# A change to a kernel

A Trainium2 kernel in Tile. Each change is traced through the code before it is run; then its result is given, and at the end why.

## The inputs

From the reference program:

~~~python
D_MODEL = 1024
BATCH = 1
SEQ = 1024
DEPTH = 1
PLE_DIM = 256
EPS = 1e-6
A_HEAD_DIM = 128
A_HEADS = (D_MODEL // 2) // A_HEAD_DIM
A_DIM = A_HEADS * A_HEAD_DIM
QKV_CONV_WIDTH = 4
CHUNK = 64
POOL_WINDOWS = (2, 4, 8, 16)
POOL_GROUPS = len(POOL_WINDOWS)
POOL_DIM = D_MODEL // 4
POOL_GROUP_DIM = POOL_DIM // POOL_GROUPS
CONV_HEADS = 4
CONV_DIM = D_MODEL // 4
CONV_WIDTH = 3
D_MIX = A_DIM + POOL_DIM + CONV_DIM
IN_SIZES = (A_DIM, A_DIM, A_DIM, A_DIM, A_HEADS, A_HEADS, POOL_DIM, CONV_DIM, CONV_DIM, CONV_DIM)
D_IN = sum(IN_SIZES)
D_FF = -(-8 * D_MODEL // (3 * 256)) * 256
kernel_name = 'hybrid_parallel_deltanet_pool_shortconv'
_drawn_inputs = setup_inputs
def setup_inputs(seed: int = 0) -> dict:
    key = jax.random.key(seed)
    ks = jax.random.split(key, 24)
    f32 = jnp.float32
    nrm = lambda k, shape, scale: jax.random.normal(k, shape, f32) * scale
    dt = jnp.exp(jax.random.uniform(ks[5], (DEPTH, A_HEADS), f32, np.log(1e-3), np.log(1e-1)))
    return {
        'x': nrm(ks[0], (BATCH, SEQ, D_MODEL), 1.0),
        'p': nrm(ks[1], (DEPTH, BATCH, SEQ, PLE_DIM), 1.0),
        'norm1_g': 1.0 + nrm(ks[2], (DEPTH, D_MODEL), 0.02),
        'w_in': nrm(ks[3], (DEPTH, D_MODEL, D_IN), D_MODEL ** -0.5),
        'conv_qkv': nrm(ks[4], (DEPTH, QKV_CONV_WIDTH, 3 * A_DIM), QKV_CONV_WIDTH ** -0.5),
        'a_log': jnp.log(jax.random.uniform(ks[6], (DEPTH, A_HEADS), f32, 1.0, 16.0)),
        'dt_bias': jnp.log(jnp.expm1(dt)),
        'onorm_g': 1.0 + nrm(ks[7], (DEPTH, A_HEAD_DIM), 0.02),
        'pool_w': nrm(ks[8], (DEPTH, POOL_GROUPS, POOL_GROUP_DIM, POOL_GROUP_DIM), POOL_GROUP_DIM ** -0.5),
        'pool_scale': 1.0 + nrm(ks[9], (DEPTH, POOL_DIM), 0.02),
        'sconv_w': nrm(ks[10], (DEPTH, CONV_WIDTH, CONV_DIM), CONV_WIDTH ** -0.5),
        'w_out': nrm(ks[11], (DEPTH, D_MIX, D_MODEL), D_MIX ** -0.5),
        'norm2_g': 1.0 + nrm(ks[12], (DEPTH, D_MODEL), 0.02),
        'w_gate': nrm(ks[13], (DEPTH, D_MODEL, D_FF), D_MODEL ** -0.5),
        'w_up': nrm(ks[14], (DEPTH, D_MODEL, D_FF), D_MODEL ** -0.5),
        'w_down': nrm(ks[15], (DEPTH, D_FF, D_MODEL), D_FF ** -0.5),
        'ple_proj': nrm(ks[16], (DEPTH, PLE_DIM, D_MODEL), PLE_DIM ** -0.5),
        'ple_gate': nrm(ks[17], (DEPTH, D_MODEL, D_MODEL), D_MODEL ** -0.5),
        'final_g': 1.0 + nrm(ks[18], (D_MODEL,), 0.02),
    }
def setup_inputs(seed=0):
    import zlib
    import numpy as np
    out = dict(_drawn_inputs(seed))
    spreads = {}
    factors = {'norm1_g': 2.87,
     'onorm_g': 89.114,
     'pool_scale': 95.486,
     'norm2_g': 14.799,
     'final_g': 24.422,
     'ple_gate': 23.8,
     'p': 8.0,
     'ple_proj': 8.0}
    for name, (base, spread) in spreads.items():
        noise = np.random.default_rng([zlib.crc32(name.encode()), seed]).standard_normal(out[name].shape)
        drawn = base * np.exp(spread * noise) if base else spread * noise
        out[name] = __import__('jax').numpy.asarray(drawn.astype(out[name].dtype))
    for name, factor in factors.items():
        out[name] = (out[name] * factor).astype(out[name].dtype)
    return out
~~~

## The kernel

This version passes the check below. Parts that the changes do not touch are left out, as marked.

~~~python
import heapq
from contextlib import ExitStack
import concourse.bass as bass
import concourse.tile as tile
from concourse import mybir
from concourse.masks import make_identity
from concourse._compat import with_exitstack
F32 = mybir.dt.float32
F32R = mybir.dt.float32r
AF = mybir.ActivationFunctionType
ALU = mybir.AluOpType
PSUM = bass.MemoryType.PSUM
DRAM = bass.MemoryType.DRAM
P = 128
S = 1024
HALF = 512
D = 1024
KT = 8
NH = 4
NT = 8
NFF = 22
EPS = 1e-6
V_N1, V_N2, V_FG, V_TAP, V_STAP, V_PS, V_ON = 0, 8, 16, 24, 72, 78, 80
V_IWIN, V_ICNT, V_ALOG, V_DT = 81, 83, 115, 119
NV = 123
T_R, T_F, T_T, T_32, T_64 = 0.216, 0.223, 0.115, 0.045, 0.1
class Flow:
    def __init__(self):
# ... lines 29 to 42 stand in the diff
    def step(self):
        _, _, gen = heapq.heappop(self.due)
        self.chain = self.now
        w = next(gen, None)
        if w is None:
            return
        if isinstance(w, tuple):
            ev, delay = w
        elif isinstance(w, Event):
            ev, delay = w, 0.0
        else:
            ev, delay = None, w
        if ev is not None and not ev.done:
            ev.waiting.append((gen, delay))
        else:
            self.spawn(gen, max(delay, ev.at + delay - self.now if ev is not None else 0.0))
    def tick(self, cost):
        self.now = self.chain = self.now + cost
        while self.due and self.due[0][0] <= self.now:
            self.step()
    def until(self, *events):
        while not all(e.done for e in events):
            self.now = max(self.now, self.due[0][0])
            self.step()
# ... lines 67 to 91 left out
class Event:
    def __init__(self, flow, count=1):
        self.flow, self.count, self.done, self.at, self.waiting = flow, count, False, 0.0, []
    def set(self, delay=0.0):
        self.count -= 1
        self.at = max(self.at, self.flow.now + delay)
        if self.count == 0:
            self.done = True
            for gen, d in self.waiting:
                self.flow.spawn(gen, self.at - self.flow.now + d)
class Slots:
# ... lines 103 to 116 stand in the diff
    tc: tile.TileContext,
    xT: bass.AP,
    pT: bass.AP,
# ... lines 120 to 130 left out
):
# ... lines 132 to 134 left out
    fl = Flow()
    vec, act, pool = Engine(fl, nc.vector, "vec"), Engine(fl, nc.scalar, "act"), Engine(fl, nc.gpsimd, "pool")
    const = ctx.enter_context(tc.tile_pool(name="const", bufs=1))
    stg = ctx.enter_context(tc.tile_pool(name="stg", bufs=2))
    psA = ctx.enter_context(tc.tile_pool(name="psA", bufs=3, space=PSUM))
    psB = ctx.enter_context(tc.tile_pool(name="psB", bufs=5, space=PSUM))
    scr = ctx.enter_context(tc.tile_pool(name="scr", bufs=1, space=DRAM))
    gen = ctx.enter_context(tc.tile_pool(name="gen", bufs=49))
    ldx = ctx.enter_context(tc.tile_pool(name="ldx", bufs=1))
    uid = [0]
    def nm(s):
        uid[0] += 1
        return f"{s}_{uid[0]}"
    def unit(dtype=F32, shape=(P, HALF)):
        return gen.tile(list(shape), dtype, tag="u", name=nm("u"))
    def load(src, tag, pool_, shape=(P, HALF)):
# ... lines 151 to 160 stand in the diff
        return ap.rearrange("p (t c) -> p t c", c=P)
    def half(hf):
        return slice(hf * HALF, (hf + 1) * HALF)
    vt = const.tile([P, NV], F32, name="vt")
    ident = const.tile([P, P], F32, name="ident")
    make_identity(nc, ident)
    ones = const.tile([P, P], F32, name="ones")
# ... lines 168 to 171 left out
    mhalf = const.tile([P, 8], F32, name="mhalf")
    pool.memset(mhalf, -0.5)
    def split(raw, hi, lo):
        act.copy(out=hi, in_=raw)
        vec.tensor_tensor(out=lo, in0=raw, in1=hi.bitcast(F32), op=ALU.subtract)
    def split_unit(raw, u=unit):
        hi, lo = u(F32R), u(F32R)
        split(raw, hi, lo)
        return hi, lo
    def w_tiles(hp=None, th="wh", tl="wl"):
        hp = hp or stg
        return (hp.tile([P, KT, P], F32R, tag=th, name=nm(th)),
                hp.tile([P, KT, P], F32R, tag=tl, name=nm(tl)))
    class Weights:
        def __init__(self, srcs):
            self.srcs, self.raw, self.running, self.ready = list(srcs), [], [], []
        def fetch(self):
            if self.srcs and len(self.raw) < 2:
                src, kind = self.srcs.pop(0)
                raw = stg.tile([P, KT, P], F32, tag="wr", name=nm("wr"))
                sync.dma_start(out=raw, in_=src)
                self.raw.append((raw, kind))
# ... lines 194 to 201 left out
        def prepare(self, n=1):
            for _ in range(n):
                if self.raw:
                    self.running.append(self.split_next())
                    fl.spawn(self.running[-1])
        def next(self):
            while not self.ready:
                for _ in self.running.pop(0):
                    pass
            self.running = [g for g in self.running if g.gi_frame is not None]
            return self.ready.pop(0)
    def mm(out, lhsT, rhs, start, stop):
        pe.matmul(out=out, lhsT=lhsT, rhs=rhs, start=start, stop=stop)
    def products(out, terms, quantum=6):
        n, c = len(terms), 0
        for i, (wh, wl, ah, al) in enumerate(terms):
            for lhsT, rhs in ((wh, ah), (wh, al), (wl, ah)):
# ... lines 219 to 273 stand in the diff
            k, hf = divmod(len(xq), 2)
# ... lines 275 to 364 stand in the diff
    egc = gce[:, 1, :].rearrange("p (t h) -> p t h", h=NH)
    gc_d = scr.tile([2, NT, NH, P], F32, name="gc_d")
# ... lines 367 to 387 stand in the diff
            return vt[:, o:o + NH].unsqueeze(1).broadcast_to([P, NT, NH])
        ya, yb, un, den, s2, pol, gg = (g32(n) for n in ("ya", "yb", "un", "den", "s2", "pol", "gg"))
        vec.tensor_tensor(out=ya, in0=abt[:, :, 0:4], in1=abt[:, :, 8:12], op=ALU.add)
        vec.tensor_tensor(out=yb, in0=abt[:, :, 4:8], in1=abt[:, :, 12:16], op=ALU.add)
        vec.tensor_tensor(out=ya, in0=ya, in1=rep(V_DT), op=ALU.add)
# ... lines 393 to 397 left out
        vec.tensor_scalar(out=den, in0=un, scalar1=2.0, scalar2=None, op0=ALU.add)
        vec.reciprocal(out=den, in_=den)
        vec.tensor_tensor(out=un, in0=un, in1=den, op=ALU.mult)
        vec.tensor_tensor(out=s2, in0=un, in1=un, op=ALU.mult)
        vec.tensor_scalar(out=pol, in0=s2, scalar1=1.0 / 17.0, scalar2=None, op0=ALU.mult)
        for n in (15, 13, 11, 9, 7, 5, 3):
            vec.scalar_tensor_tensor(out=pol, in0=pol, scalar=1.0 / n, in1=s2, op0=ALU.add, op1=ALU.mult)
        vec.scalar_tensor_tensor(out=pol, in0=pol, scalar=1.0, in1=un, op0=ALU.add, op1=ALU.mult)
        vec.tensor_scalar(out=ya, in0=ya, scalar1=0.0, scalar2=None, op0=ALU.max)
        vec.scalar_tensor_tensor(out=ya, in0=pol, scalar=2.0, in1=ya, op0=ALU.mult, op1=ALU.add)
        vec.scalar_tensor_tensor(out=gg, in0=ya, scalar=-1.0,
                                 in1=ea.unsqueeze(1).broadcast_to([P, NT, NH]),
                                 op0=ALU.mult, op1=ALU.mult)
        vec.tensor_scalar(out=beta, in0=beta, scalar1=1.0, scalar2=None, op0=ALU.add)
        vec.reciprocal(out=beta, in_=beta)
        yield fl.left()
        ps = bank(True)
# ... lines 415 to 419 left out
        vec.tensor_copy(out=gce[:, 0, :], in_=ps[:, 0:32])
        vec.tensor_copy(out=gl, in_=ps[:, 32:64])
        act.activation(out=gce[:, 1, :], in_=gce[:, 0, :], func=AF.Exp)
        vec.tensor_tensor(out=ekl.rearrange("p t h -> p (t h)"), in0=gl, in1=gce[:, 0, :], op=ALU.subtract)
# ... lines 424 to 426 left out
        ps = bank(True)
# ... lines 428 to 430 left out
        vec.tensor_copy(out=gcT, in_=ps[0:64, 0:P])
# ... lines 432 to 434 left out
        todo = [(h, hf) for h in range(NH) for hf in range(2)]
        for h, hf in todo:
# ... lines 437 to 440 left out
        for (h, hf), w in zip(todo, ws):
# ... lines 442 to 445 left out
            act.activation(out=w, in_=w, func=AF.Exp, scale=-1.0)
            act.dma_start(out=q4(w_d[h, hf]), in_=w)
# ... lines 448 to 462 stand in the diff
            yield fl.left()
            for i in range(1, 4):
                vec.scalar_tensor_tensor(out=a, in0=q4(t[:, i:i + HALF]),
# ... lines 466 to 471 stand in the diff
    def z_evac(h):
# ... lines 473 to 478 stand in the diff
            yield 0
        return evac
    def events(*shape):
        if len(shape) == 1:
            return [Event(fl) for _ in range(shape[0])]
        return [events(*shape[1:]) for _ in range(shape[0])]
    kq = [[None, None] for _ in range(NH)]
# ... lines 486 to 492 stand in the diff
    zs_d = scr.tile([NH, 2, P, HALF], F32, name="zs_d")
    U = small([P, 2, NT, P], "U")
    EA = small([64, 2, NT, 64], "EA")
# ... lines 496 to 506 left out
        ps = bank(True)
# ... lines 508 to 511 left out
    def k_prep(h, hf):
        yield gates_done
        yield k_ev[h][hf]
        sl = slice(hf * 4, hf * 4 + 4)
        ps = transposes(kq[h][hf][:, :, 0, :])
        sumsq(ps, h, 0, hf)
        kk_[h][hf] = unit(shape=(P, 4, P))
        vec.tensor_tensor(out=kk_[h][hf], in0=q4(ps), in1=bc(ekl[:, sl, h], P), op=ALU.mult)
        yield fl.left()
        rk = one.tile([P, 4], F32, tag="rk", bufs=3, name=nm("rk"))
        vec.tensor_scalar(out=rk, in0=ssk[:, h, 0, sl], scalar1=EPS, scalar2=None, op0=ALU.add)
# ... lines 523 to 527 left out
        vec.tensor_tensor(out=cfv[:, h, sl], in0=rk, in1=beta[:, sl, h], op=ALU.mult)
        vec.tensor_tensor(out=bt2[:, h, sl], in0=cfv[:, h, sl], in1=rk, op=ALU.mult)
        vec.scalar_tensor_tensor(out=cfr[:, h, sl], in0=bt2[:, h, sl], scalar=-1.0, in1=egc[:, sl, h],
                                 op0=ALU.mult, op1=ALU.mult)
# ... lines 532 to 537 stand in the diff
        fl.pe(4 * T_F)
        yield 0.3
# ... lines 540 to 547 left out
        ps = transposes(kq[h][hf][:, :, 1, :])
        sumsq(ps, h, 1, hf)
        q2_ev[h][hf].set(fl.left())
    def v_prep(h, hf):
        yield v_ev[h][hf]
        yield l_ev[h][hf]
        ps = transposes(vv[h][hf])
        vb[h][hf] = unit(shape=(P, 4, P))
        vec.tensor_tensor(out=vb[h][hf], in0=q4(ps), in1=bc(cfv[:, h, hf * 4:hf * 4 + 4], P),
                          op=ALU.mult)
# ... lines 558 to 563 stand in the diff
        for i in range(2):
            h = 2 * pr + i
# ... lines 566 to 594 left out
        act.copy(out=E.rearrange("p i t (x g) -> p (i t) g x", g=2), in_=Eg.rearrange("p g n x -> p n g x"))
# ... lines 596 to 603 left out
        for ps, b in ((xa, 0), (xb, 2)):
# ... lines 605 to 611 left out
        act.copy(out=X[0:32, :], in_=xa[0:32, :])
        act.copy(out=X[64:96, :], in_=xb[64:96, :])
        yield fl.left()
        ya_, yb_ = bank(True), bank(True)
        for ps, b in ((ya_, 0), (yb_, 2)):
# ... lines 617 to 645 left out
            yield 0.1
        for _ in range(3):
# ... lines 648 to 659 stand in the diff
        ps = bank(True)
        for t in range(4):
            mm(ps[:, t * P:(t + 1) * P], kq[h][hf][:, t, 0, :], kq[h][hf][:, t, 1, :], True, True)
        fl.pe(4 * T_F)
        yield 0.3
        at = unit(shape=(P, 4, P))
        vec.tensor_tensor(out=at, in0=q4(ps), in1=w, op=ALU.mult)
        pool.affine_select(out=at, in_=at, pattern=[[0, 4], [1, P]], compare_op=ALU.is_ge,
                           fill=0.0, base=0, channel_multiplier=-1)
        vec.tensor_tensor(out=kq[h][hf][:, :, 1, :], in0=kq[h][hf][:, :, 1, :], in1=er, op=ALU.mult)
# ... lines 670 to 751 left out
        sl = slice(hf * 4, hf * 4 + 4)
        m = one.tile([P, 4], F32, tag="om", bufs=4, name=nm("om"))
        vec.tensor_scalar(out=m, in0=ssk[:, h, 1, sl], scalar1=EPS, scalar2=EPS * P,
                          op0=ALU.add, op1=ALU.mult)
        vec.scalar_tensor_tensor(out=m, in0=osq[:, h, sl], scalar=1.0 / P, in1=m,
                                 op0=ALU.mult, op1=ALU.add)
        pool.tensor_tensor(out=of[:, h, sl], in0=m, in1=mhalf[:, 0:4], op=ALU.pow)
        yield fl.left()
        vec.tensor_tensor(out=vb[h][hf], in0=vb[h][hf], in1=bc(of[:, h, sl], P), op=ALU.mult)
        yield fl.left()
        ps = transposes(vb[h][hf])
        yield 0.2
        vec.scalar_tensor_tensor(out=z, in0=ps, scalar=vt[:, V_ON:V_ON + 1], in1=z,
                                 op0=ALU.mult, op1=ALU.mult)
# ... lines 766 to 781 left out
    def reload():
        for hf in range(2):
            yield in_done[hf]
            for k in (4, 5, 6, 0, 1):
                yield mx_ev[k][hf]
                yield from ldw_slots.take()
                t = load_wt(mx_d[k, hf])
# ... lines 789 to 808 stand in the diff
            act.activation(out=a, in_=t[:, 1:1 + HALF], func=AF.Copy, scale=vt[:, tap:tap + 1])
            prod[hf] = (t, a)
            yield fl.left()
            for i in range(1, 3):
                vec.scalar_tensor_tensor(out=a, in0=t[:, 1 + i:1 + i + HALF],
# ... lines 814 to 823 stand in the diff
    pool.memset(pw_sb, 0.0)
    for g in range(4):
        r = slice(64 * (g % 2), 64 * (g % 2) + 64)
        sync.dma_start(out=pw_sb[r, g // 2, r], in_=pool_w[g])
    HB = 16
    def pool_evac(c):
        xs = [None]
        n_ev = Event(fl, 2)
        def evac(ps, hf):
            if hf == 0:
# ... lines 834 to 839 stand in the diff
    def pool_rest(c, xs, n_ev):
        yield n_ev
# ... lines 842 to 845 left out
        vec.tensor_copy(out=sa[:, 0:1], in_=xs[:, 0:1])
        vec.tensor_tensor(out=sa[:, 1:], in0=xs[:, 1:], in1=xs[:, :S - 1], op=ALU.add)
# ... lines 848 to 858 left out
        first = one.tile([P, HB], F32, tag="plf", bufs=1, name=nm("plf"))
        vec.tensor_tensor(out=first, in0=sa[:, 0:HB], in1=vt[:, V_ICNT + c * HB:V_ICNT + (c + 1) * HB],
                          op=ALU.mult)
        vec.tensor_tensor(out=first, in0=first, in1=xs[:, 0:HB], op=ALU.subtract)
        vec.scalar_tensor_tensor(out=sa, in0=sa, scalar=vt[:, V_IWIN + c:V_IWIN + c + 1],
                                 in1=xs, op0=ALU.mult, op1=ALU.subtract)
        vec.tensor_copy(out=sa[:, 0:HB], in_=first)
        yield fl.left()
        for hf in range(2):
# ... lines 868 to 875 left out
    def mk_dst(kind, h):
        def dst(hf):
            if kind == "v":
                vv[h][hf] = unit(shape=(P, 4, P))
                return vv[h][hf]
            if kind == "k":
# ... lines 882 to 887 stand in the diff
            for kind, b0, ev in (("k", 4, k_ev), ("q", 0, q_ev)):
                blocks.append((b0 + h, conv_evac(V_TAP + (b0 + h) * 4, mk_dst(kind, h), ev[h]),
                               (kq_slots, kq_slots) if kind == "k" else ()))
        for h in (2 * pr, 2 * pr + 1):
            blocks.append((8 + h, conv_evac(V_TAP + (8 + h) * 4, mk_dst("v", h), v_ev[h]), ()))
        if pr == 0:
            for h in range(NH):
                blocks.append((12 + h, z_evac(h), ()))
    for c in range(2):
# ... lines 897 to 908 stand in the diff
            for f in (k_prep, q_prep, v_prep):
                fl.spawn(f(h, hf))
    for pr in range(2):
# ... lines 912 to 933 stand in the diff
        for hf in range(2):
            ps = gemm(w, hT[hf])
# ... lines 936 to 942 stand in the diff
    korder = (4, 5, 6, 0, 1, 7, 2, 3)
    ssq2 = [None, None]
    x1_ev = [Event(fl, KT), Event(fl, KT)]
    h2_ev = [Event(fl, KT), Event(fl, KT)]
    xl_ = []
    def xl_load(n):
        if n < 2 * KT:
            xl_.append(load(xT[n % KT, :, half(n // KT)], "ldx", ldx))
    def out_evac(ps, j, hf):
# ... lines 952 to 957 stand in the diff
            act.activation(out=ssq2[hf], in_=x, func=AF.Square)
        else:
            sq = unit()
            act.activation(out=sq, in_=x, func=AF.Square)
            yield fl.left()
            vec.tensor_tensor(out=ssq2[hf], in0=ssq2[hf], in1=sq, op=ALU.add)
# ... lines 964 to 975 stand in the diff
            yield fl.left()
    xl_load(0)
    for hf in range(2):
        fl.until(mix_done[hf])
        fl.spawn(norm2(hf))
        for j in range(KT):
            w = wts.next()
            wts.prepare()
# ... lines 984 to 991 stand in the diff
    x2_ev = [Event(fl, KT), Event(fl, KT)]
    def down_evac(ps, j, hf, last):
        vec.tensor_tensor(out=x1[hf][j], in0=ps, in1=x1[hf][j], op=ALU.add)
# ... lines 995 to 998 left out
    def down(group, last=False):
        for hf in range(2):
            for j in range(KT):
                ps = bank(True)
                products(ps, [(w[0][:, j, :], w[1][:, j, :]) + a[hf] for w, a in group])
# ... lines 1004 to 1014 stand in the diff
        ts_, a = [unit2(), unit2()], [None, None]
        for hf in range(2):
            fl.until(h2_ev[hf])
# ... lines 1018 to 1022 left out
        for hf in range(2):
            ps = gemm(wu, h2[hf])
            fl.spawn(ff_up(ps, ts_[hf], a, hf), 0.3)
            if hf == 0:
                wts.prepare(2)
        wdn = wts.next()
        if len(group) == 2:
# ... lines 1030 to 1077 stand in the diff
    a = {k: np.asarray(v) for k, v in inputs.items()}
    def c(v):
        return np.ascontiguousarray(v)
    def blocks(w):
# ... lines 1082 to 1085 left out
    w_in = a["w_in"][0]
    AD = 512
    main = np.concatenate([w_in[:, :4 * AD], w_in[:, 4 * AD + 8:]], axis=1)
    ab = w_in[:, 4 * AD:4 * AD + 8].reshape(KT, P, 8).transpose(1, 0, 2)
# ... lines 1090 to 1095 left out
    vecs = np.concatenate([
        cols(a["norm1_g"][0]), cols(a["norm2_g"][0]), cols(a["final_g"]), taps, staps,
        cols(a["pool_scale"][0]), cols(a["onorm_g"][0]), iwin, icnt,
        np.broadcast_to(a["a_log"][0], (P, NH)), np.broadcast_to(a["dt_bias"][0], (P, NH))], axis=1)
# ... lines 1100 to 1113 left out
def kernel(**inputs):
# ... lines 1115 to 1119 left out
    for name, arr in layout(inputs).items():
        arrays[f"in_{name}_dram"] = arr
        args.append(nc.dram_tensor(f"in_{name}_dram", arr.shape, mybir.dt.from_np(arr.dtype),
                                   kind="ExternalInput").ap())
    args.append(nc.dram_tensor("out_0_dram", (KT, P, S), F32, kind="ExternalOutput").ap())
# ... lines 1125 to 1129 left out
~~~

## The check

Each version is built for the chip and then run in the instruction-level simulator with its race detector on. The run must end, and the outputs must be finite and agree with the reference within bounds. A version can fail by a data race, a semaphore race, a deadlock, NaN or inf, wrong values, a read of memory that it has not written, or a refusal by the build. The simulator fills memory that was never written with NaN and refuses most reads of bytes that still belong to an earlier tile. Tile gives a tile its slot at its first write; tiles of one tag take their slots in the order in which the code first writes them, while other ready work may be reordered; a deadlock over slots is found when the kernel is built.

## Change 1, to the kernel above

~~~diff
--- before.py
+++ after.py
@@ -29,14 +29,14 @@
         self.now, self.seq, self.due, self.free, self.chain = 0.0, 0, [], {}, 0.0
     def left(self):
         return max(0.0, self.chain - self.now) + 0.15
+    def lag(self, name):
+        return max(0.0, self.free.get(name, 0.0) - self.now) + 0.05
     def pe(self, cost):
         self.now += cost
         self.chain = max(self.chain, self.now)
     def take(self, slots):
-        while slots.n == 0:
-            self.now = max(self.now, self.due[0][0])
-            self.step()
-        slots.n -= 1
+        for ev in slots.take():
+            self.until(ev)
     def spawn(self, gen, delay=0.0):
         self.seq += 1
         heapq.heappush(self.due, (self.now + delay, self.seq, gen))
@@ -103,14 +103,23 @@
     def __init__(self, flow, n):
         self.flow, self.n, self.queue = flow, n, []
     def take(self):
-        while self.n == 0:
+        if self.n == 0:
             self.queue.append(Event(self.flow))
             yield self.queue[-1]
-        self.n -= 1
+        else:
+            self.n -= 1
+    def after(self, n):
+        left = [n]
+        def used():
+            left[0] -= 1
+            if left[0] == 0:
+                self.give()
+        return used
     def give(self):
-        self.n += 1
         if self.queue:
             self.queue.pop(0).set()
+        else:
+            self.n += 1
 @with_exitstack
 def kernel_body(
     ctx: ExitStack,
@@ -151,10 +160,18 @@
         t = pool_.tile(list(shape), F32, tag=tag, name=nm(tag))
         sync.dma_start(out=t, in_=src)
         return t
+    mm_slots, held = Slots(fl, 3), set()
     def bank(small=False):
         if small:
             return psB.tile([P, HALF], F32, tag="dn", name=nm("dn"))
-        return psA.tile([P, HALF], F32, tag="mm", name=nm("mm"))
+        fl.take(mm_slots)
+        ps = psA.tile([P, HALF], F32, tag="mm", name=nm("mm"))
+        held.add(id(ps))
+        return ps
+    def free(ps):
+        if id(ps) in held:
+            held.remove(id(ps))
+            mm_slots.give()
     def bc(col, n):
         return col.unsqueeze(2).broadcast_to([col.shape[0], col.shape[1], n])
     def q4(ap):
@@ -219,55 +236,30 @@
                 mm(out, lhsT, rhs, i == 0 and lhsT is wh and rhs is ah, i == n - 1 and lhsT is wl)
                 c += 1
                 if c % quantum == 0 or c == 3 * n:
-                    fl.tick(T_R * (quantum if c % quantum == 0 else c % quantum))
+                    fl.tick(T_R * out.shape[-1] / HALF * (quantum if c % quantum == 0 else c % quantum))
     def gemm(w, acts, order=range(KT), small=False):
         ps = bank(small)
         products(ps, [(w[0][:, k, :], w[1][:, k, :]) + acts[k] for k in order])
         return ps
-    pp_d = scr.tile([KT, 2, P, HALF], F32, name="pp_d")
-    pH = [[None, None], [None, None]]
-    pw = [None, None]
-    praw = [None, None]
-    proj = ple_proj.rearrange("k p (j c) -> k p j c", c=P)
     ph1 = ctx.enter_context(ExitStack())
     one = ph1.enter_context(tc.tile_pool(name="one", bufs=1))
     pre = ph1.enter_context(tc.tile_pool(name="pre", bufs=3))
     ldz = ph1.enter_context(tc.tile_pool(name="ldz", bufs=4))
-    kq_slots, ldw_slots = Slots(fl, 9), Slots(fl, 3)
+    kq_slots, ldw_slots, pre_slots = Slots(fl, 9), Slots(fl, 3), Slots(fl, 3)
     def big(dtype=F32):
         return one.tile([P, S], dtype, tag="kq", bufs=9, name=nm("kq"))
-    pr_ = [[None, None], [None, None]]
-    p_ev = [Event(fl), Event(fl)]
-    for k in range(2):
-        t = big()
-        kq_slots.n -= 1
-        pr_[0][k], pr_[1][k] = t[:, 0:HALF], t[:, HALF:S]
-    for k in range(2):
-        praw[k] = stg.tile([P, KT, P], F32, tag="wr", name=nm("wr"))
-        sync.dma_start(out=praw[k][:, 0:4], in_=proj[k, :, 0:4])
-        sync.dma_start(out=pr_[0][k], in_=pT[k, :, half(0)])
-    sync.dma_start(out=vt, in_=vecs)
-    for k in range(2):
-        sync.dma_start(out=praw[k][:, 4:8], in_=proj[k, :, 4:8])
-        sync.dma_start(out=pr_[1][k], in_=pT[k, :, half(1)])
-    for k in range(2):
-        pw[k] = w_tiles()
-    def p_split(hf):
-        r = slice(4 * hf, 4 * hf + 4)
-        for k in range(2):
-            split(praw[k][:, r], pw[k][0][:, r], pw[k][1][:, r])
-            yield fl.left()
-            t = big(F32R)
-            kq_slots.n -= 1
-            pH[hf][k] = t[:, 0:HALF], t[:, HALF:S]
-            split(pr_[hf][k], *pH[hf][k])
-            if hf == 1:
-                kq_slots.give()
-            yield fl.left()
-        p_ev[hf].set()
-    hT = [[None] * KT, [None] * KT]
-    ssq1 = [None, None]
-    x_done = [Event(fl, KT), Event(fl, KT)]
+    def load_wt(src):
+        t = one.tile(list(src.shape), F32, tag="ldw", bufs=3, name=nm("ldw"))
+        sync.dma_start(out=t, in_=src)
+        return t
+    def small(shape, name):
+        return one.tile(list(shape), F32, name=name)
+    N0 = 3
+    w0 = [w_tiles(), w_tiles(), tuple(big(F32R).rearrange("p (k c) -> p k c", c=P) for _ in range(2))]
+    raw0 = [stg.tile([P, KT, P], F32, tag="wr", name=nm("wr")) for _ in range(2)]
+    raw0.append(big().rearrange("p (k c) -> p k c", c=P))
+    for _ in range(3):
+        fl.take(kq_slots)
     xq = []
     def x_load():
         if len(xq) < 16:
@@ -275,90 +267,96 @@
             x = unit()
             sync.dma_start(out=x, in_=xT[k, :, half(hf)])
             xq.append(x)
+    def w0_load(b, r):
+        sync.dma_start(out=raw0[b][:, r], in_=w_in[first[b], :, r])
+    first = (4, 0, 5)
+    abr = small([P, KT, 8], "abr")
+    ra, rb = slice(0, 4), slice(4, 8)
+    sync.dma_start(out=vt, in_=vecs)
+    w0_load(0, ra)
+    x_load()
+    x_load()
+    w0_load(1, ra)
+    x_load()
+    w0_load(2, ra)
+    x_load()
+    x_load()
+    x_load()
+    w0_load(0, rb)
+    x_load()
+    w0_load(1, rb)
+    x_load()
+    w0_load(2, rb)
+    sync.dma_start(out=abr, in_=w_ab)
+    hT = [[None] * KT, [None] * KT]
+    ssq1 = [None, None]
+    x_ev = [[Event(fl) for _ in range(2)] for _ in range(KT)]
+    x_done = [Event(fl, KT), Event(fl, KT)]
+    w0_ev = [[Event(fl), Event(fl)] for _ in range(N0)]
+    def w0_split(b, r, ev):
+        split(raw0[b][:, r], w0[b][0][:, r], w0[b][1][:, r])
+        ev.set(fl.left())
     def x_proc():
+        todo = {(0, 0): (0, ra, 0), (0, 1): (1, ra, 0), (1, 0): (2, ra, 0),
+                (2, 0): (0, rb, 1), (2, 1): (1, rb, 1), (3, 0): (2, rb, 1)}
         for k in range(KT):
             for hf in range(2):
+                if (k, hf) in todo:
+                    b, r, e = todo[k, hf]
+                    w0_split(b, r, w0_ev[b][e])
                 x = xq[2 * k + hf]
                 g = vt[:, V_N1 + k:V_N1 + k + 1]
                 hi, lo = unit(F32R), unit(F32R)
                 act.activation(out=hi, in_=x, func=AF.Copy, scale=g)
-                if k == 0:
-                    ssq1[hf] = unit()
-                    act.activation(out=ssq1[hf], in_=x, func=AF.Square)
-                else:
-                    sq = unit()
-                    act.activation(out=sq, in_=x, func=AF.Square)
                 vec.scalar_tensor_tensor(out=lo, in0=x, scalar=g, in1=hi.bitcast(F32),
                                          op0=ALU.mult, op1=ALU.subtract)
-                if k > 0:
-                    vec.tensor_tensor(out=ssq1[hf], in0=ssq1[hf], in1=sq, op=ALU.add)
                 hT[hf][k] = (hi, lo)
+                x_ev[k][hf].set(fl.left())
+                sq = unit()
+                act.activation(out=sq, in_=x, func=AF.Square)
+                if k == 0:
+                    ssq1[hf] = sq
+                else:
+                    pool.tensor_tensor(out=ssq1[hf], in0=ssq1[hf], in1=sq, op=ALU.add)
                 x_done[hf].set(fl.left())
                 x_load()
-                yield fl.left()
-    def rstd_rows(ssq, out):
+                yield fl.lag("act")
+        kq_slots.give()
+    def rstd(ssq, n=4):
         ps = bank(True)
-        for t in range(4):
+        for t in range(n):
             mm(ps[:, t:t + 1], ssq[:, t * P:(t + 1) * P], ones[:, 0:1], True, True)
-        fl.pe(4 * T_F)
+        fl.pe(n * T_F)
         ms = const.tile([P, 4], F32, tag="ms", bufs=2, name=nm("ms"))
-        vec.tensor_scalar(out=ms, in0=ps[:, 0:4], scalar1=1.0 / D, scalar2=EPS,
+        vec.tensor_scalar(out=ms[:, 0:n], in0=ps[:, 0:n], scalar1=1.0 / D, scalar2=EPS,
                           op0=ALU.mult, op1=ALU.add)
         rs = const.tile([P, 4], F32, tag="rs", bufs=2, name=nm("rs"))
-        pool.tensor_tensor(out=rs, in0=ms, in1=mhalf[:, 0:4], op=ALU.pow)
-        yield fl.left()
-        dg = unit()
-        for t in range(4):
+        pool.tensor_tensor(out=rs[:, 0:n], in0=ms[:, 0:n], in1=mhalf[:, 0:n], op=ALU.pow)
+        yield fl.left()
+        return rs
+    def rows(rs, dg, n=4):
+        for t in range(n):
             vec.tensor_scalar(out=dg[:, t * P:(t + 1) * P], in0=ident, scalar1=rs[:, t:t + 1],
                               scalar2=None, op0=ALU.mult)
         yield fl.left()
-        ps2 = bank(True)
-        mm(ps2, ones, dg, True, True)
-        fl.pe(4 * T_R)
-        out.append(ps2)
-    rstdB = [None, None]
+        ps = bank(True)
+        mm(ps[:, 0:n * P], ones, dg[:, 0:n * P], True, True)
+        fl.pe(n * T_R)
+        return ps
+    rstdB, rs1 = [None, None], [None, None]
+    rs_done = [Event(fl), Event(fl)]
     rstd_done = [Event(fl), Event(fl)]
     def rstd1(hf):
         yield x_done[hf]
-        out = []
-        yield from rstd_rows(ssq1[hf], out)
+        rs1[hf] = yield from rstd(ssq1[hf])
+        rs_done[hf].set(0.0)
+        ps = yield from rows(rs1[hf], unit())
         rstdB[hf] = unit()
-        act.copy(out=rstdB[hf], in_=out[0])
+        act.copy(out=rstdB[hf], in_=ps)
         rstd_done[hf].set(fl.left())
-    for _ in range(6):
-        x_load()
-    fl.spawn(p_split(0), 3.5)
-    fl.spawn(p_split(1), 4.0)
-    fl.spawn(x_proc(), 8.0)
+    fl.spawn(x_proc(), 3.5)
     for hf in range(2):
         fl.spawn(rstd1(hf))
-    def pp_evac(ps, j, hf):
-        t = unit()
-        (vec.tensor_copy if j % 2 else act.copy)(out=t, in_=ps)
-        (pool if j % 2 else act).dma_start(out=pp_d[j, hf], in_=t)
-        yield 0
-    for jh, hf in ((0, 0), (0, 1), (1, 0), (1, 1)):
-        fl.until(p_ev[0] if jh + hf == 0 else p_ev[1])
-        for j in range(4 * jh, 4 * jh + 4):
-            ps = bank(j % 2 == 1)
-            products(ps, [(pw[k][0][:, j, :], pw[k][1][:, j, :]) + pH[hf][k] for k in range(2)], 3)
-            fl.spawn(pp_evac(ps, j, hf), 0.2)
-    for _ in range(4):
-        kq_slots.give()
-    def load_wt(src):
-        t = one.tile(list(src.shape), F32, tag="ldw", bufs=3, name=nm("ldw"))
-        sync.dma_start(out=t, in_=src)
-        return t
-    def small(shape, name):
-        return one.tile(list(shape), F32, name=name)
-    abr = small([P, KT, 8], "abr")
-    sync.dma_start(out=abr, in_=w_ab)
-    abw = one.tile([P, KT, 16], F32R, name="abw")
-    abz = one.tile([P, KT, 16], F32R, name="abz")
-    pool.memset(abz.bitcast(F32), 0.0)
-    act.copy(out=abw[:, :, 0:8], in_=abr)
-    act.copy(out=abz[:, :, 0:8], in_=abr)
-    vec.tensor_tensor(out=abw[:, :, 8:16], in0=abr, in1=abw[:, :, 0:8].bitcast(F32), op=ALU.subtract)
     beta, ekl, egl = (small([P, NT, NH], n) for n in ("beta", "ekl", "egl"))
     gce = small([P, 2, 32], "gce")
     gc = gce[:, 0, :].rearrange("p (t h) -> p t h", h=NH)
@@ -367,21 +365,14 @@
     w_d = scr.tile([NH, 2, P, HALF], F32, name="w_d")
     gates_done = Event(fl)
     w_done = [Event(fl, 2) for _ in range(NH)]
-    def gates(pss):
-        yield rstd_done[0]
-        yield rstd_done[1]
-        ab_sb = [unit(), unit()]
+    def gates(ps):
+        yield rs_done[0]
+        yield rs_done[1]
+        abt = small([P, NT, 16], "abt")
         for hf in range(2):
-            vec.tensor_tensor(out=ab_sb[hf][0:16, :], in0=pss[hf][0:16, :], in1=rstdB[hf][0:16, :],
-                              op=ALU.mult)
-        yield fl.left()
-        ps = bank(True)
-        for t in range(NT):
-            pe.transpose(out=ps[:, t * 16:(t + 1) * 16], in_=ab_sb[t // 4][0:16, (t % 4) * P:(t % 4 + 1) * P],
-                         identity=ident[0:16, 0:16])
-        fl.pe(8 * T_T)
-        abt = small([P, NT, 16], "abt")
-        vec.tensor_copy(out=abt.rearrange("p t c -> p (t c)"), in_=ps[:, 0:NT * 16])
+            r = slice(4 * hf, 4 * hf + 4)
+            vec.tensor_tensor(out=abt[:, r, :], in0=ps[:, 0:NT * 16].rearrange("p (t c) -> p t c", c=16)[:, r, :],
+                              in1=bc(rs1[hf], 16), op=ALU.mult)
         def g32(name):
             return small([P, NT, NH], name)
         def rep(o):
@@ -448,15 +439,18 @@
             w_done[h].set(fl.left() + 2.6)
             yield fl.left()
     def conv_evac(tap, dst, ready):
-        prev = [None]
+        prev, used = [None], pre_slots.after(2)
         def evac(ps, hf):
+            yield rstd_done[1]
+            yield from pre_slots.take()
             t = pre.tile([P, HALF + 3], F32, tag="pre", name=nm("pre"))
             if hf == 0:
                 pool.memset(t[:, 0:3], 0.0)
             else:
                 act.copy(out=t[:, 0:3], in_=prev[0][:, HALF:HALF + 3])
-            yield rstd_done[hf]
+                used()
             vec.tensor_tensor(out=t[:, 3:], in0=ps, in1=rstdB[hf], op=ALU.mult)
+            free(ps)
             prev[0] = t
             a = dst(hf)
             act.activation(out=a, in_=q4(t[:, 0:HALF]), func=AF.Copy, scale=vt[:, tap:tap + 1])
@@ -466,6 +460,7 @@
                                          scalar=vt[:, tap + i:tap + i + 1],
                                          in1=a, op0=ALU.mult, op1=ALU.add)
                 yield fl.left()
+            used() if hf == 0 else pre_slots.give()
             act.activation(out=a, in_=a, func=AF.Silu)
             ready[hf].set(fl.left())
         return evac
@@ -473,6 +468,7 @@
         def evac(ps, hf):
             t = unit()
             vec.tensor_tensor(out=t, in0=ps, in1=rstdB[hf], op=ALU.mult)
+            free(ps)
             act.activation(out=t, in_=t, func=AF.Silu)
             act.dma_start(out=zs_d[h, hf], in_=t)
             z_done[h][hf].set(fl.left() + 2.6)
@@ -486,7 +482,7 @@
     vv = [[None, None] for _ in range(NH)]
     vb = [[None, None] for _ in range(NH)]
     kk_ = [[None, None] for _ in range(NH)]
-    L = [None] * NH
+    L, L_ev = [None] * NH, [Event(fl) for _ in range(NH)]
     k_ev, q_ev, v_ev, l_ev, vb_ev, q2_ev, z_done = (events(NH, 2) for _ in range(7))
     ssk = small([P, NH, 2, NT], "ssk")
     bt2, cfr, cfv, osq, of = (small([P, NH, NT], n) for n in ("bt2", "cfr", "cfv", "osq", "of"))
@@ -532,6 +528,8 @@
         if hf == 0:
             yield from kq_slots.take()
             L[h] = big().rearrange("p (t c) -> p t c", c=P)
+            L_ev[h].set()
+        yield L_ev[h]
         ps = bank(True)
         for t in range(4):
             mm(ps[:, t * P:(t + 1) * P], kq[h][hf][:, t, 0, :], kq[h][hf][:, t, 0, :], True, True)
@@ -558,6 +556,7 @@
         vb_ev[h][hf].set(fl.left())
     u_ev = events(2)
     def pair_solve(pr):
+        yield k_ev[2 * pr][0]
         yield from kq_slots.take()
         Lt = [None, None]
         Lp = None
@@ -648,12 +647,8 @@
             kq_slots.give()
         u_ev[pr].set(fl.left())
     def att(h, hf, out):
-        while ldw_slots.n < 2:
-            yield from ldw_slots.take()
-            ldw_slots.n += 1
-            if ldw_slots.n < 2:
-                yield 1.0
-        ldw_slots.n -= 2
+        yield from ldw_slots.take()
+        yield from ldw_slots.take()
         w = load_wt(q4(w_d[h, hf]))
         er = load_wt(gc_d[1, hf * 4:hf * 4 + 4, h, :].partition_broadcast(P))
         yield 2.5
@@ -789,20 +784,24 @@
                 fl.spawn(to_mix(k, hf, t), 2.6)
                 yield fl.left()
     def sconv_evacs(c, finish):
-        bufc, prod = {}, {}
+        bufc, prod, used = {}, {}, pre_slots.after(2)
         c_ev, h_ev = events(2), events(2)
         def use_c(ps, hf):
             t = unit()
             vec.tensor_tensor(out=t, in0=ps, in1=rstdB[hf], op=ALU.mult)
+            free(ps)
             bufc[hf] = t
             yield 0
         def use_h(ps, hf):
+            yield from pre_slots.take()
             t = pre.tile([P, HALF + 3], F32, tag="pre", name=nm("pre"))
             if hf == 0:
                 pool.memset(t[:, 0:3], 0.0)
             else:
                 act.copy(out=t[:, 0:3], in_=prod[0][0][:, HALF:HALF + 3])
+                used()
             vec.tensor_tensor(out=t[:, 3:], in0=ps, in1=rstdB[hf], op=ALU.mult)
+            free(ps)
             vec.tensor_tensor(out=t[:, 3:], in0=t[:, 3:], in1=bufc[hf], op=ALU.mult)
             a = bufc[hf]
             tap = V_STAP + c * 3
@@ -814,10 +813,12 @@
                                          scalar=vt[:, tap + i:tap + i + 1],
                                          in1=a, op0=ALU.mult, op1=ALU.add)
                 yield fl.left()
+            used() if hf == 0 else pre_slots.give()
             vec.tensor_tensor(out=a, in0=a, in1=rstdB[hf], op=ALU.mult)
         def use_b(ps, hf):
             a = prod[hf][1]
             vec.tensor_tensor(out=a, in0=ps, in1=a, op=ALU.mult)
+            free(ps)
             yield from finish(6 + c, hf, a)
         return use_c, use_h, use_b
     pw_sb = small([P, 2, P], "pw_sb")
@@ -834,6 +835,7 @@
                 xs[0] = big()
                 fl.spawn(pool_rest(c, xs, n_ev))
             vec.tensor_tensor(out=xs[0][:, half(hf)], in0=ps, in1=rstdB[hf], op=ALU.mult)
+            free(ps)
             n_ev.set(fl.left())
             yield 0
         return evac
@@ -882,6 +884,7 @@
                 kq[h][hf] = big().rearrange("p (t a c) -> p t a c", a=2, c=P)
             return kq[h][hf][:, :, 0 if kind == "k" else 1, :]
         return dst
+    PLE = ((0, 0, HALF), (1, 0, HALF // 2), (1, HALF // 2, HALF))
     blocks = []
     for pr in range(2):
         for h in (2 * pr, 2 * pr + 1):
@@ -897,12 +900,13 @@
         blocks.append((16 + c, pool_evac(c), (kq_slots,)))
         ec, eh, eb = sconv_evacs(c, to_dram if c == 0 else to_mix)
         blocks += [(20 + c, ec, ()), (22 + c, eh, ()), (18 + c, eb, ())]
-    srcs = [(w_in[b], tuple) for b, _, _ in blocks]
+    srcs = [(w_in[b], tuple) for b, _, _ in blocks[N0:]]
     srcs += [(w_out[j], tuple) for _ in range(2) for j in range(KT)]
     for f in range(NFF):
         srcs += [(w_gate[f], tuple), (w_up[f], tuple),
                  (w_down[f].rearrange("p (j c) -> p j c", c=P), lambda: (wd, "dh", "dl"))]
-    srcs += [(ple_gate[j], tuple) for _ in range(2) for j in range(KT)]
+    srcs += [(ple_proj[k].rearrange("p (j c) -> p j c", c=P), lambda: (wd, "dh", "dl")) for k in range(2)]
+    srcs += [(ple_gate[j], tuple) for _ in PLE for j in range(KT)]
     wts = Weights(srcs)
     for h in range(NH):
         for hf in range(2):
@@ -912,22 +916,43 @@
         fl.spawn(pair_solve(pr))
         fl.spawn(pair_scan(pr, to_mix if pr else to_dram))
     fl.spawn(reload())
-    wts.fetch()
-    wts.fetch()
-    wts.prepare()
-    fl.until(*x_done)
-    pss = []
-    for hf in range(2):
-        ps = bank(True)
+    banks = [[bank(b == 2 or b + hf == 2) for hf in range(2)] for b in range(N0)]
+    assert tuple(b for b, _, _ in blocks[:N0]) == first
+    for k in range(KT):
+        for b in range(N0):
+            for hf in range(2):
+                fl.until(x_ev[k][hf], w0_ev[b][k // 4])
+                (wh, wl), (ah, al) = w0[b], hT[hf][k]
+                mm(banks[b][hf], wh[:, k, :], ah, k == 0, False)
+                mm(banks[b][hf], wh[:, k, :], al, False, False)
+                mm(banks[b][hf], wl[:, k, :], ah, False, k == KT - 1)
+                fl.tick(3 * T_R)
+            if k == KT // 2 and b < 2:
+                wts.fetch()
+            if k == KT - 1 and b == 0:
+                wts.prepare()
+    for b in range(N0):
+        for sl in blocks[b][2]:
+            fl.take(sl)
+        for hf in range(2):
+            fl.spawn(blocks[b][1](banks[b][hf], hf), 0.1)
+    abw = one.tile([P, KT, 16], F32R, name="abw")
+    abz = one.tile([P, KT, 16], F32R, name="abz")
+    pool.memset(abz.bitcast(F32), 0.0)
+    act.copy(out=abw[:, :, 0:8], in_=abr)
+    act.copy(out=abz[:, :, 0:8], in_=abr)
+    vec.tensor_tensor(out=abw[:, :, 8:16], in0=abr, in1=abw[:, :, 0:8].bitcast(F32), op=ALU.subtract)
+    ps = bank(True)
+    for t in range(NT):
         for k in range(KT):
-            hi, lo = hT[hf][k]
-            mm(ps[0:16, :], abw[:, k, :], hi, k == 0, False)
-            mm(ps[0:16, :], abz[:, k, :], lo, False, k == KT - 1)
-            if k % 4 == 3:
-                fl.tick(8 * T_R)
-        pss.append(ps)
-    fl.spawn(gates(pss))
-    for n, (blk, evac, slots) in enumerate(blocks):
+            for i, ab in enumerate((abw, abz)):
+                mm(ps[:, t * 16:t * 16 + 16], hT[t // 4][k][i][:, (t % 4) * P:(t % 4 + 1) * P], ab[:, k, :],
+                   k + i == 0, k + i == KT)
+        fl.tick(16 * T_32)
+    fl.spawn(gates(ps))
+    kq_slots.give()
+    kq_slots.give()
+    for n, (blk, evac, slots) in enumerate(blocks[N0:]):
         for sl in slots:
             fl.take(sl)
         w = wts.next()
@@ -936,7 +961,7 @@
             fl.spawn(evac(ps, hf), 0.3)
             if hf == 0:
                 wts.prepare()
-            if n == len(blocks) - 1:
+            if blk == blocks[-1][0]:
                 in_done[hf].set(0.3)
     x1 = [[None] * KT, [None] * KT]
     h2 = [[None] * KT, [None] * KT]
@@ -952,6 +977,7 @@
         xl = xl_.pop(0)
         x = x1[hf][j] = unit()
         vec.tensor_tensor(out=x, in0=ps, in1=xl, op=ALU.add)
+        free(ps)
         xl_load(hf * KT + j + 1)
         if j == 0:
             ssq2[hf] = unit()
@@ -964,12 +990,12 @@
         x1_ev[hf].set(fl.left())
     def norm2(hf):
         yield x1_ev[hf]
-        out = []
-        yield from rstd_rows(ssq2[hf], out)
+        rs = yield from rstd(ssq2[hf])
+        ps = yield from rows(rs, unit())
         yield 0.3
         for j in range(KT):
             t = unit()
-            vec.scalar_tensor_tensor(out=t, in0=x1[hf][j], scalar=vt[:, V_N2 + j:V_N2 + j + 1], in1=out[0],
+            vec.scalar_tensor_tensor(out=t, in0=x1[hf][j], scalar=vt[:, V_N2 + j:V_N2 + j + 1], in1=ps,
                                      op0=ALU.mult, op1=ALU.mult)
             h2[hf][j] = split_unit(t)
             h2_ev[hf].set(fl.left())
@@ -984,8 +1010,8 @@
             ps = gemm(w, mix[hf], order=korder)
             fl.spawn(out_evac(ps, j, hf), 0.3)
     ph1.close()
-    gen2 = ctx.enter_context(tc.tile_pool(name="gen2", bufs=20))
-    wd = ctx.enter_context(tc.tile_pool(name="wd", bufs=3))
+    gen2 = ctx.enter_context(tc.tile_pool(name="gen2", bufs=22))
+    wd = ctx.enter_context(tc.tile_pool(name="wd", bufs=4))
     def unit2(dtype=F32):
         return gen2.tile([P, HALF], dtype, tag="u2", name=nm("u2"))
     x2 = [[None] * KT, [None] * KT]
@@ -1004,11 +1030,27 @@
                 fl.spawn(down_evac(ps, j, hf, last), 0.3)
     def ff_gate(ps, t):
         act.activation(out=t, in_=ps, func=AF.Silu)
+        free(ps)
         yield 0
     def ff_up(ps, t, a, hf):
         vec.tensor_tensor(out=t, in0=ps, in1=t, op=ALU.mult)
+        free(ps)
         yield fl.left()
         a[hf] = split_unit(t, unit2)
+    pH = [[None, None], [None, None]]
+    def p_proc():
+        ps_ = [[load_unit2(pT[k, :, half(hf)]) for k in range(2)] for hf in range(2)]
+        yield 3.0
+        for hf in range(2):
+            for k in range(2):
+                pH[hf][k] = split_unit(ps_[hf][k], unit2)
+                yield fl.left()
+        p_ev.set()
+    def load_unit2(src):
+        t = unit2()
+        sync.dma_start(out=t, in_=src)
+        return t
+    p_ev = Event(fl)
     group = []
     for f in range(NFF):
         wg = wts.next()
@@ -1030,48 +1072,64 @@
             down(group)
             group = []
         group.append((wdn, a))
+    fl.spawn(p_proc())
+    wts.prepare(2)
     fl.tick(2.0)
     down(group, last=True)
-    ldp = ctx.enter_context(tc.tile_pool(name="ldp", bufs=2))
-    x3 = [[None] * KT, [None] * KT]
-    ssq3 = [None, None]
-    x3_ev = [Event(fl, KT), Event(fl, KT)]
-    def gate_evac(ps, pp, j, hf):
-        t = x3[hf][j] = unit2()
-        act.activation(out=t, in_=ps, func=AF.Sigmoid)
-        yield fl.left()
-        vec.tensor_tensor(out=t, in0=t, in1=pp, op=ALU.mult)
-        vec.tensor_tensor(out=t, in0=t, in1=x1[hf][j], op=ALU.add)
+    def gate_evac(ps, pp, j, hf, r, ssq, ev):
+        n = r.stop - r.start
+        t = unit2()
+        act.activation(out=t[:, 0:n], in_=ps[:, 0:n], func=AF.Sigmoid)
+        free(ps)
+        yield fl.left()
+        vec.tensor_tensor(out=t[:, 0:n], in0=t[:, 0:n], in1=pp[:, 0:n], op=ALU.mult)
+        x = x1[hf][j][:, r]
+        vec.tensor_tensor(out=x, in0=t[:, 0:n], in1=x, op=ALU.add)
         yield fl.left()
         if j == 0:
-            ssq3[hf] = unit2()
-            act.activation(out=ssq3[hf], in_=t, func=AF.Square)
+            ssq.append(t)
+            act.activation(out=t[:, 0:n], in_=x, func=AF.Square)
         else:
-            act.activation(out=pp, in_=t, func=AF.Square)
+            act.activation(out=t[:, 0:n], in_=x, func=AF.Square)
             yield fl.left()
-            vec.tensor_tensor(out=ssq3[hf], in0=ssq3[hf], in1=pp, op=ALU.add)
-        x3_ev[hf].set(fl.left())
-    fin = Event(fl, 2)
-    def norm3(hf):
-        yield x3_ev[hf]
-        out = []
-        yield from rstd_rows(ssq3[hf], out)
-        yield 0.3
+            vec.tensor_tensor(out=ssq[0][:, 0:n], in0=ssq[0][:, 0:n], in1=t[:, 0:n], op=ALU.add)
+        ev.set(fl.left())
+    fin = Event(fl, len(PLE))
+    def norm3(hf, r, ssq, ev):
+        n = r.stop - r.start
+        yield ev
+        rs = yield from rstd(ssq[0], n // P)
+        ps = yield from rows(rs, unit2(), n // P)
+        yield 0.1
         for j in range(KT):
-            vec.scalar_tensor_tensor(out=x3[hf][j], in0=x3[hf][j], scalar=vt[:, V_FG + j:V_FG + j + 1], in1=out[0],
+            x = x1[hf][j][:, r]
+            vec.scalar_tensor_tensor(out=x, in0=x, scalar=vt[:, V_FG + j:V_FG + j + 1], in1=ps[:, 0:n],
                                      op0=ALU.mult, op1=ALU.mult)
-            sync.dma_start(out=outT[j, :, half(hf)], in_=x3[hf][j])
+            sync.dma_start(out=outT[j, :, half(hf)][:, r], in_=x)
             yield fl.left()
         fin.set()
-    for hf in range(2):
+    pw = [wts.next(), wts.next()]
+    def embed(hf, r, j):
+        ps = bank(True)
+        products(ps[:, 0:r.stop - r.start],
+                 [(pw[k][0][:, j, :], pw[k][1][:, j, :]) + tuple(a[:, r] for a in pH[hf][k]) for k in range(2)])
+        return ps
+    fl.until(p_ev)
+    steps = [(hf, slice(a, b), j) for hf, a, b in PLE for j in range(KT)]
+    pps = [embed(*steps[0]), embed(*steps[1])]
+    for i, (hf, r, j) in enumerate(steps):
+        if j == 0:
+            ssq, ev = [], Event(fl, KT)
+            fl.spawn(norm3(hf, r, ssq, ev))
+        w = wts.next()
+        wts.prepare()
         fl.until(x2_ev[hf])
-        fl.spawn(norm3(hf))
-        for j in range(KT):
-            w = wts.next()
-            wts.prepare()
-            pp = load(pp_d[j, hf], "ldp", ldp)
-            ps = gemm(w, x2[hf])
-            fl.spawn(gate_evac(ps, pp, j, hf), 0.3)
+        ps = bank()
+        products(ps[:, 0:r.stop - r.start],
+                 [(w[0][:, k, :], w[1][:, k, :]) + tuple(a[:, r] for a in x2[hf][k]) for k in range(KT)])
+        fl.spawn(gate_evac(ps, pps.pop(0), j, hf, r, ssq, ev), 0.3)
+        if i + 2 < len(steps):
+            pps.append(embed(*steps[i + 2]))
     fl.until(fin)
 def layout(inputs):
     import numpy as np
~~~

### Trace

**1. Hunks in order.**
- `Flow.lag`, `Flow.take`, `Slots.take/give/after`: trace-time counters that set emission order.
- `bank`/`free`: `mm_slots`=3 gates psA tag "mm".
- `products`: tick cost.
- PLE prologue and `pp_d` removed; `w0`, `raw0` (tags wh/wl/wr/kq), `abr`, interleaved loads; `pre_slots`=3.
- `x_proc`: `w0_split`, `ssq1` summed on pool.
- `rstd`/`rows` replace `rstd_rows`.
- `gates(ps)` reads one psB bank, scaled by `rs1`.
- conv, z, sconv, pool, out, ff evacs: `free`, `pre_slots`.
- `L_ev`, `k_ev` wait, `att` takes two ldw slots.
- `PLE`, `srcs` reordered.
- Six banks for the first blocks; new ab matmuls.
- gen2 20→22, wd 3→4, `p_proc`, `embed`, PLE loop; `ldp` removed.

**2. First blocks.** `blocks[:3]` gives b0 = 4, 0 (h=0), 5 (h=1), equal to `first`. `bank(b == 2 or b + hf == 2)`: (0,0), (0,1), (1,0) go to psA; (1,1), (2,0), (2,1) go to psB. Each has its own bank, with start only at `k == 0`. The splits of `ra` and `rb` cover k 0–7, and `fl.until(..., w0_ev[b][k // 4])` emits each split before its matmul.

**3. psB ("dn", 5 slots) early on.** Three are held at least until `rstd_done[1]`. `rstd` takes a fourth, released by the `ms` op. The ab bank is live until `gates`, which needs only `rs1`. `rows` banks are released by `act.copy`. Can one deadlock? With three held plus ab, one slot cycles, and each cycling user frees without needing another bank. No cycle forms.

**4. kq counter (9).** Three taken → 6; `x_proc` end gives one → 7; blocks 4 and 5 take two each → 3; two gives → 5. The `w0[2]` tiles are released after the k=7 matmuls, all emitted before the gives. Counter and tiles agree.

**5. ab matmuls.** Output `ps[:, t*16:t*16+16]`, 128 columns in all, F32R operands. Start is `k + i == 0`, only (0,0). Stop is `k + i == KT`, only (7,1). The Trainium skill, "PSUM — Partial Sum Buffer", states that a first matmul clears bits, not data, so finished groups t−1 keep their values. `abt[:, r, :]` is written for both halves; `bc(rs1[hf], 16)` is [P,4,16]. The "rs" tag has 2 bufs and both are read by `gates` long before `norm2`.

**6. `pre_slots`.** The hf=0 tile is given after two `used()` calls (halo copy, end of taps); hf=1 gives directly. The queue is FIFO with hand-over, so hf=0 is emitted before hf=1 and `prev[0]` is set. First six evacs: (4,0), (4,1), (0,0) take; (4,0)'s slot returns, then (0,1) proceeds. No starvation. Each `free(ps)` follows the emitted last read of `ps`. Whether `pool_rest` lines 868–875 use a psA bank is not printed.

**7. `use_h` now may wait.** `use_b` reads `prod[hf]` a full 48-matmul block later, about 5 modelled µs per half; conv blocks finished well earlier, so slots are free.

**8. `att`.** Two separate takes of 3 slots could leave several holders with one each. Two atts with one slot each leave a third for one of them; three concurrent would stall the trace. The caller is left out.

**9. wd (4 slots).** After the loop, `group` holds f=20, 21 (flush at `len(group) == 2` leaves sizes 1,2,1,2; f=21 → 2). Adding two `ple_proj` splits makes 4. Fits exactly. Whether `wts.prepare(2)` finds both raws depends on `split_next`, left out; `next()` finds work if one is running.

**10. gen2 (22 slots) at `p_proc`.** `group` holds a: 2 entries × 2 halves × (hi, lo) = 8. `p_proc` adds 4 raws and 8 split tiles = 20. `ts_` of f=21 is 2 more until split: 22 at most. x2 is created in lines 995–998, left out. If it lives in gen2 (32 tiles) it could not fit the old 20 either, so it uses `unit`. During PLE: pH 8, ssq up to 2, several `t`, one `dg`. Fits.

**11. SBUF growth.** gen2 +4 KiB, wd +8 KiB (two tags × 4 KiB), ldp −4 KiB: +8 KiB. Phase 2: gen 98, stg 24, ldx 2, gen2 44, wd 32 = 200 KiB, plus const. Bytes: 204800 + vt 492→512 + ident 512 + ones 512 + mhalf 32 + ms/rs 4×32=128 = 206496. The Trainium skill, "SBUF — State Buffer", gives about 208 KiB usable, leaving about 6,300 B for lines 168–171, which are left out. Phase 1: ab_sb gone, no growth. Fits on printed lines.

**12. PLE loop, psB.** `pps` holds 2 embeds ahead, plus one awaiting `gate_evac`. At i: `gate_evac` spawned at +0.3, `embed(i+2)` ticks 6×0.216 = 1.3, so sigmoid is emitted within it and the `pp` read shortly after. Live: about 3–4, plus `norm3`'s `rows` bank held over 8 ops. Peak: pp(i), pp(i+1), pp(i+2), rows = 4; pp(i+3) follows a gemm of 2.6–5.2 µs, by which time pp(i)'s read is emitted. The first two embeds follow `down`, whose last evac is emitted at +0.3. Within 5.

**13. In-place `x1`.** `gate_evac` writes `x1[hf][j][:, r]`; gemms read `x2`, a split copy emitted before `x2_ev`. `pp` in PSUM with `t` in SBUF is one PSUM input, legal on VectorE. `ssq[0]` is appended at j=0 before j=1's add, one gemm later. For n=256: `rstd` and `rows` read `ssq[:, 0:256]`, `ms[:, 0:2]`, `dg[:, 0:256]`, all written. Output covers hf0 0:512, hf1 0:256 and 256:512. Sources: 24 gate blocks for 24 steps.

**14. Pool add.** `ssq1` and `sq` are SBUF fp32, legal on GpSimd; same partitions per core, with Tile's semaphores. `pp_d`'s removal drops only its own DMAs. `vt` now loads first.

**15. Weighing.** No fault follows from printed lines. The remaining risks are build-time: a slot cycle under the new emission order (steps 8, 10, 12) and the SBUF margin. The riskiest new access is `pp` held in psB, closed by its read in `gate_evac` being emitted before `embed(*steps[i + 2])` of the next trip. Expected to pass.

Verdict before the run: it passes the check (chance of passing: 62 in 100).

### Result

The version passed the check.

## Why change 1 passed

A near version deadlocked:

~~~text
DeadlockException: Deadlock detected!
Tile wr_26_179 (needed by I-180, InstDMACopy from kernel.py::194) is waiting for a slot of tag 'wr' of pool 'stg' (bufs=2); all of that tag's slots are held by wr_7_104, wr_8_105.
If the tiles on a line above must be live at the same time, raise bufs= for their tag or give some of them another tag.
  line 1162, in kernel: with tile.TileContext(nc) as tc:
~~~

From that version to this one (the hunks that bear on the fault; 13 others are left out):

~~~diff
--- before.py
+++ after.py
@@ -898,7 +917,4 @@
         fl.spawn(pair_scan(pr, to_mix if pr else to_dram))
     fl.spawn(reload())
-    for b, r in ((0, 0), (1, 0)):
-        fl.until(w0_ev[b][r])
-    wts.fetch()
     banks = [[bank(b == 2 or b + hf == 2) for hf in range(2)] for b in range(N0)]
     assert tuple(b for b, _, _ in blocks[:N0]) == first
@@ -912,6 +928,7 @@
                 mm(banks[b][hf], wl[:, k, :], ah, False, k == KT - 1)
                 fl.tick(3 * T_R)
+            if k == KT // 2 and b < 2:
+                wts.fetch()
             if k == KT - 1 and b == 0:
-                wts.fetch()
                 wts.prepare()
     for b in range(N0):
~~~

The tightest place is tag "wr" of `stg` (`bufs=2`). `raw0[0]` and `raw0[1]` fill both slots, and each is last read by its `rb` split, which `x_proc` emits at (2, 0) and (2, 1).

The near version called `wts.fetch()` after waiting only for `w0_ev[b][0]`, the `ra` splits. Counting `nm` calls in this version's printed lines, with the fetch put back at its earlier place, matches the message. 1–6 are the `w0` tiles, `wr_7` and `wr_8` are the two raws, 9 is `raw0[2]`, 10–17 are x loads, 18–25 are the units of trips (0, 0) and (0, 1), and `wr_26` is that fetch. Its DMA asked for a third slot before the last readers of both holders were written. The message names the waiter and the holders, not the rest of the cycle. Likely the later x loads on `sync`, and the "u" tiles first written after them, stood behind it. Tile found this while building, so no program resulted.

This version fetches under `if k == KT // 2 and b < 2:`. At k = 4, `fl.until(x_ev[k][hf], w0_ev[b][k // 4])` has already waited for `w0_ev[b][1]`. The fetch at b = 0 thus follows the last read of `raw0[0]`, and the one at b = 1 follows that of `raw0[1]`.

The rule comes from the message and the code: with every slot of a tag held, a new tile waits for a holder's last reader.

On a chip. No chip run of this version is shown, and a pass in the simulator leaves that open.

The trace in hindsight. No single step decided it: step 15 rested on steps 2–14 finding no fault. Step 12 is false in one number: `products` now scales its tick by `out.shape[-1] / HALF`, so `embed` ticks 1.3 only for the 8 steps of 512 columns and about 0.65 for the 16 steps of 256. That is still above the 0.3 delay, so the step's conclusion stands. The trace missed the tightest place. It counted psB, kq, pre, wd and gen2 slots but never "wr". Step 2 quoted `w0_ev[b][k // 4]` only for the matmuls, not for the moved `wts.fetch()`, and step 15 ranked `pp` in psB as the riskiest access. Steps 6, 8, 9, 10 and 11 rested partly on left-out lines; step 10 inferred where `x2` lives, and step 7 rested on modelled time. The pass settles the slot doubts of steps 8, 10 and 12 and the SBUF margin of step 11 for this build.

To carry over. When a Tile change moves a prefetch or adds hand-made tiles under an existing tag, count that tag's live tiles at each new first write. If all `bufs` are held, confirm that a holder's last reader is emitted before that write.
